# A change to a kernel

A Trainium2 kernel in Tile. Each change is traced through the code before it is run; then its result is given, and at the end why.

## The inputs

From the reference program:

~~~python
D_MODEL = 1024
BATCH = 1
SEQ = 256
DEPTH = 1
HEAD_DIM = 64
DIL_GROUPS = ((128, 1), (512, 4), (2048, 16))
A_HEADS_PER_GROUP = 4
A_HEADS = A_HEADS_PER_GROUP * len(DIL_GROUPS)
A_OUT = A_HEADS_PER_GROUP * HEAD_DIM
B_HEADS = 4
B_V_DIM = 2 * HEAD_DIM
B_OUT = B_HEADS * B_V_DIM
C_HEADS = 4
C_OUT = C_HEADS * HEAD_DIM
IDX_HEADS = 8
IDX_DIM = 64
TOPK_MAX = 256
D_FF = 2816
NUM_BUCKETS = 32
MAX_DISTANCE = 2048
BIAS_HEADS = A_HEADS + B_HEADS + C_HEADS
Q_BLOCK = 128
RMS_EPS = 1e-6
A_QKV_COLS = 3 * A_HEADS * HEAD_DIM
B_QK_COLS = 4 * B_HEADS * HEAD_DIM
B_V_COLS = B_HEADS * B_V_DIM
C_COLS = C_HEADS * HEAD_DIM + 2 * HEAD_DIM
IDX_COLS = IDX_HEADS * IDX_DIM + IDX_DIM + IDX_HEADS
GATE_COLS = 3 * D_MODEL
N_IN = A_QKV_COLS + B_QK_COLS + B_V_COLS + C_COLS + IDX_COLS + GATE_COLS
DEPTH_2 = 2
MEM_LEN = 256
MLA_HEADS = 8
MLA_NOPE = 64
MLA_ROPE = 32
MLA_V = 64
MLA_Q_RANK = 384
MLA_KV_RANK = 256
ROPE_BASE = 10000.0
NSA_HEADS = 8
NSA_KV_HEADS = 2
NSA_DH = 64
def setup_inputs(seed=0):
    out = dict(first_inputs(seed))
    for name, value in second_inputs(seed + 1).items():
        if name != "x":
            out[name + "_2"] = value
    return out
def setup_inputs(seed=0):
    import zlib
    import numpy as np
    out = dict(_drawn_inputs(seed))
    spreads = {}
    factors = {'diff_lambda': 6.145,
     'ffn2_norm': 3.001,
     'ln_in_g_2': 2.715,
     'ln_mem_g_2': 8.0,
     'ln_mem_b_2': 5.563,
     'mla_cq_g_2': 8.0,
     'mla_ckv_g_2': 8.0,
     'nsa_pe_k_2': 8.0,
     'nsa_w1_k_2': 3.304,
     'nsa_b1_k_2': 8.0,
     'nsa_w2_k_2': 3.446,
     'nsa_pe_v_2': 8.0,
     'nsa_b1_v_2': 8.0,
     'ffn_conv_b_2': 6.474}
    for name, (base, spread) in spreads.items():
        noise = np.random.default_rng([zlib.crc32(name.encode()), seed]).standard_normal(out[name].shape)
        drawn = base * np.exp(spread * noise) if base else spread * noise
        out[name] = __import__('jax').numpy.asarray(drawn.astype(out[name].dtype))
    for name, factor in factors.items():
        out[name] = (out[name] * factor).astype(out[name].dtype)
    return out
~~~

## The kernel

This version passes the check below. Parts that the changes do not touch are left out, as marked.

~~~python
import math
from contextlib import ExitStack
import numpy as np
import concourse.bacc as bacc
import concourse.bass as bass
import concourse.tile as tile
from concourse import bass_utils, mybir
F32 = mybir.dt.float32
F32R = mybir.dt.float32r
BF16 = mybir.dt.bfloat16
AF = mybir.ActivationFunctionType
ALU = mybir.AluOpType
AX = mybir.AxisListType.X
S = 256
D = 1024
DFF = 2816
NEG = -float(2.0 ** 100)
SENT = -3.0e38
ALPHA = 4.0 ** 0.25
DIL = ((128, 1), (512, 4), (2048, 16))
P = 128
NRAW, NSPLIT, NPT, CV = 2, 4, 4, 512
def cols(*rs):
    return np.concatenate([np.arange(a, b) for a, b in rs])
def weight_plan():
# ... lines 26 to 48 left out
    for l in range(2):
        L = str(l)
# ... lines 51 to 63 left out
def pack_weight(inp, entry):
# ... lines 65 to 75 left out
    for g in groups:
        wg = w[:, g].reshape(nk, P, len(g))
        for k in range(0, nk, kc):
            p = np.ascontiguousarray(wg[k:k + kc].transpose(1, 0, 2))
            n = p.shape[1] * p.shape[2]
            info.append((off, n, p.shape[2]))
            off += p.size
            flat.append(p.reshape(-1))
    return np.concatenate(flat), info
VEC = ["ffn1_norm", "mix_norm", "ffn2_norm", "ln_in_g_2", "ln_in_b_2", "ln_mem_g_2", "ln_mem_b_2"]
VEC_L = ["ln1_g_2", "ln1_b_2", "ln2_g_2", "ln2_b_2", "ln3_g_2", "ln3_b_2"]
def rel_bucket(dist):
    n = np.maximum(dist, 0)
    nf = np.maximum(n, 1).astype(np.float32)
    large = 16 + (np.log(nf / np.float32(16)) / np.float32(math.log(128)) * np.float32(16)).astype(np.int32)
    return np.where(n < 16, n, np.minimum(large, 31))
def shape_constants():
# ... lines 93 to 95 left out
    dist = u - 127
    onehot = np.zeros((32, 4, 384), np.float32)
    neg = np.zeros((20, 384), np.float32)
    for g, (w, d) in enumerate(DIL + ((S, 1),)):
        ok = (dist >= 0) & (dist <= w) & (dist % d == 0)
        onehot[rel_bucket(dist)[ok], g, u[ok]] = 1.0
        neg[4 * g:4 * g + 4 if g < 3 else 20, ~ok] = NEG
    c["onehot"] = onehot
    c["uneg"] = neg
    p = np.arange(P)[:, None]
    j = np.arange(256)[None, :]
    rel = P + p - j
    c["causal"] = np.where(rel >= 0, 0.0, NEG).astype(np.float32)
    ang = np.arange(S, dtype=np.float32)[:, None] * (
        np.float32(10000.0) ** (-np.arange(0, 32, 2, dtype=np.float32) / np.float32(32)))[None, :]
    cs, sn = np.cos(ang), np.sin(ang)
    rope = np.concatenate([cs, cs, -sn, sn], axis=1).astype(np.float32)
    c["rope"] = np.ascontiguousarray(rope.reshape(2, P, 64).transpose(1, 0, 2))
    t = np.arange(S)
    vrow = (t >= 31).astype(np.float32).reshape(2, P).T
    blk = (np.arange(P)[:, None] // 16 == np.arange(8)[None, :]).astype(np.float32)
    c["misc"] = np.ascontiguousarray(np.concatenate([vrow, blk], axis=1))
    import ml_dtypes
    slopes = 2.0 ** -(np.arange(8) + 1.0)
# ... lines 120 to 122 left out
    cend = 16 * n + 31
    tt = np.arange(S).reshape(2, P).T
    dc = tt[:, :, None, None] - cend
    cmp = np.where((dc >= 0) & (n < 15), -slopes[None, None, :, None] * dc, NEG)
# ... lines 127 to 131 left out
def pack(inp):
    arrays, where = {}, {}
    arrays["x"] = inp["x"].reshape(2, P, D)
    arrays["mem"] = inp["mem_2"].reshape(2, P, D)
    for name, entry in weight_plan().items():
        arrays["w_" + name], where[name] = pack_weight(inp, entry)
    rows = [inp[v].reshape(D) for v in VEC]
    for l in range(2):
        rows += [inp[v][l] for v in VEC_L]
    arrays["vec"] = np.stack(rows)
    arrays["rel_bias"] = inp["rel_bias"]
    arrays["dlam"] = inp["diff_lambda"].reshape(1, 256)
    qk = inp["qk_gain"].reshape(6, 64).T
# ... lines 145 to 156 left out
        lps.append(np.concatenate(parts, axis=1))
# ... lines 158 to 166 left out
class Kern:
    def __init__(self, tc, ctx, a, where):
        self.tc, self.nc, self.a, self.where = tc, tc.nc, a, where
        nc = self.nc
        pool = lambda n, b=1, **k: ctx.enter_context(tc.tile_pool(name=n, bufs=b, **k))
# ... lines 172 to 177 left out
        self.X = [self.act.tile([P, D], F32, name=f"X{t}") for t in range(2)]
        self.xT = [self.act.tile([P, 8, S], F32R, name="xT" + x) for x in "hl"]
        nc.sync.dma_start(self.X[0], a["x"][0])
        self.ident = self.const("ident", [P, P], F32)
        self.mhalf = self.cst.tile([P, 16], F32, name="mhalf")
# ... lines 183 to 185 left out
    def gain_first(self, wk):
        nc, v = self.nc, self.a["vec"]
        row = wk.tile([1, D], F32, name="row", bufs=1)
        nc.sync.dma_start(row, bass.AP(tensor=v.tensor, offset=v.offset, ap=[[0, 1], [1, D]]))
        ones = wk.tile([1, P], F32, name="ones", bufs=1)
        nc.vector.memset(ones, 1.0)
        g = [self.acc() for n in range(2)]
        for n in range(2):
            nc.tensor.matmul(g[n], ones, row[:, n * 512:n * 512 + 512], start=True, stop=True)
        return g
    def const(self, name, shape, dt, pool=None):
        t = (pool or self.cst).tile(shape, dt, name="c_" + name)
        self.nc.sync.dma_start(t, self.a["c_" + name])
        return t
    def acc(self, shape=(P, 512)):
        return self.ps.tile(list(shape), F32, name="acc", tag="acc", bufs=4)
    def mm(self, shape=(P, 512)):
        return self.ps.tile(list(shape), F32, name="mm", tag="mm", bufs=2)
    def tp(self, shape=(P, 512)):
        return self.ps.tile(list(shape), F32, name="tp", tag="tp", bufs=2)
    def small(self, n, name="sm"):
        return self.sm.tile([P, n], F32, name=name, tag=f"sm{n}")
    def later(self, f):
        if f is not None:
            self.deferred.append(f)
    def flush(self):
        fs, self.deferred = self.deferred, []
        for f in fs:
            f()
    def fill(self, n=1):
        for _ in range(n):
            if self.jobs:
                self.jobs.pop(0)()
    def weave(self, gens, fills=(), skew=0):
        gens, fills = list(gens), list(fills)
        total, done, used = 3 * len(gens), 0, 0
        live = []
        def stage(g):
            nonlocal done, used
            ok = next(g, None) is not None
            done += 1
            while used < len(fills) and used * total < done * len(fills):
                fills[used]()
                used += 1
            return ok
        for i in range(len(gens) + skew):
            if i < len(gens):
                stage(gens[i])
            if i >= skew:
                while stage(gens[i - skew]):
                    pass
        while used < len(fills):
            fills[used]()
            used += 1
    def piece(self, name, i, pool=None):
        nc = self.nc
        off, n, width = self.where[name][i]
        src = self.a["w_" + name]
        raw = self.wp.tile([P, 2048], F32, name="wraw", tag="wraw", bufs=NRAW)
        hi, lo = [(pool or self.wp).tile([P, 2048], F32R, name="w" + x, tag="w" + x, bufs=2 if pool else NSPLIT)
                  for x in ("hi", "lo")]
        cut = n // 2 if name == "ffn1_gu" and i < 2 else n
        for j in range(0, n, cut):
            nc.sync.dma_start(raw[:, j:j + cut],
                              bass.AP(tensor=src.tensor, offset=src.offset + off + j, ap=[[n, P], [1, cut]]))
        for j in range(0, n, CV):
            e = min(n, j + CV)
            self.split(hi[:, j:e], lo[:, j:e], raw[:, j:e])
        v = lambda z: z[:, :n].rearrange("p (c n) -> p c n", n=width)
        return v(hi), v(lo)
    def product(self, out, pairs, first=True, last=True):
        n = len(pairs)
        for i, (x, y) in enumerate(((0, 0), (0, 1), (1, 0))):
            for j, (L, R) in enumerate(pairs):
                self.nc.tensor.matmul(out, L[x], R[y], start=first and i == j == 0, stop=last and i == 2 and j == n - 1)
    def split(self, hi, lo, src):
        self.nc.scalar.activation(hi, src, AF.Copy)
        self.nc.vector.tensor_tensor(lo, src, hi, op=ALU.subtract)
    def gain(self, i):
        g = self.act.tile([P, D], F32, name="gain", tag="gain", bufs=2)
        v = self.a["vec"]
        self.nc.sync.dma_start(g, bass.AP(tensor=v.tensor, offset=v.offset + i * D, ap=[[0, P], [1, D]]))
        return g
    def power(self, src, scale, eps):
        n = src.shape[-1]
        v = self.small(n, "pv")
        self.nc.vector.tensor_scalar(v, src, scale, eps, op0=ALU.mult, op1=ALU.add)
        r = self.small(n, "pr")
        self.nc.gpsimd.tensor_tensor(r, v, self.mhalf[:, :n], op=ALU.pow)
        return r
    def rms_x(self, t, g):
        nc = self.nc
        xn = self.tmp.tile([P, D], F32, name="xn", tag="xn")
        ss = self.small(1, "ss")
        nc.scalar.activation(xn, self.X[t], AF.Square, accum_out=ss)
        r = self.power(ss, 1.0 / D, 1e-6)
        for j in range(2):
            sl = slice(j * 512, j * 512 + 512)
            nc.vector.scalar_tensor_tensor(xn[:, sl], self.X[t][:, sl], r, g[j], op0=ALU.mult, op1=ALU.mult)
        return xn
    def layer_norm(self, x, g, b):
        nc = self.nc
        st = self.sm.tile([P, 2, 6], F32, name="st", tag="st")
# ... lines 289 to 298 left out
    def transpose(self, src, n):
        p = self.tp((P, n, P))
        for c in range(n):
            self.nc.tensor.transpose(p[:, c], src[:, c * P:(c + 1) * P], self.ident)
        return p
    def to_xT(self, t, src, dst=None):
        hi, lo = self.half(dst or self.xT, t)
        for j in range(2):
            p = self.transpose(src[:, j * 512:j * 512 + 512], 4)
            self.split(hi[:, j * 4:j * 4 + 4], lo[:, j * 4:j * 4 + 4], p)
    def half(self, xT, t):
        return [z[:, :, t * P:t * P + P] for z in xT]
    def hand_over(self, srcs, fills=1, both=False):
        self.to_xT(0, srcs[0])
        self.fill(fills)
        if both:
            self.to_xT(1, srcs[1])
        else:
            self.later(lambda: self.to_xT(1, srcs[1]))
    def units(self, name, xT, evac, groups=None, kp=2, outer="g"):
        info = self.where[name]
        ws = {}
        def unit(g, t):
            for gg in ([g] if outer == "g" else range(len(info) // kp)):
                if gg not in ws:
                    ws[gg] = [self.piece(name, gg * kp + k) for k in range(kp)]
            w = ws[g]
            width = info[g * kp][2]
            kc = info[g * kp][1] // width
            ps = self.mm()
            for k in range(kp):
                self.product(ps[:, :width], [([z[:, k * kc + c, t * P:t * P + P] for z in xT], [z[:, c] for z in w[k]])
                                             for c in range(kc)], k == 0, k == kp - 1)
            self.flush()
            self.later(evac(g, t, ps[:, :width]))
        gs = range(len(info) // kp) if groups is None else groups
        order = [(g, t) for g in gs for t in range(2)] if outer == "g" else [(g, t) for t in range(2) for g in gs]
        return [lambda g=g, t=t: unit(g, t) for g, t in order]
    def unitsT(self, name, xT, evac, groups=None):
        def unit(g):
            w = self.piece(name, g)
            ps = self.mm((P, 2, S))
            for f in range(2):
                self.product(ps[:, f], [([z[:, k, f * P:f * P + P] for z in w], [z[:, k] for z in xT]) for k in range(8)])
            self.flush()
            self.later(evac(g, ps))
        return [lambda g=g: unit(g) for g in (range(len(self.where[name])) if groups is None else groups)]
    def run(self, us):
        for u in us:
            u()
    def down_units(self, name, hT, accs, wk):
        pieces = {}
        def run(t, *chunks):
            for i in chunks:
                if i not in pieces:
                    pieces[i] = self.piece(name, i, wk)
            for i, n in [(i, n) for i in chunks for n in range(2)]:
                w = pieces[i]
                self.product(accs[t][n], [(hT(t, i, c), [z[:, c, n * 512:n * 512 + 512] for z in w]) for c in range(2)],
                             i == 0, i == 10)
        return run
    def swiglu(self, f, wk, norm, extra={}):
        nc = self.nc
        accs = [[self.acc() for n in range(2)] for t in range(2)]
        H, W = {}, {}
        def up(t, i):
            if i not in W:
                W[i] = [self.piece(f + "_gu", i * 2 + k) for k in range(2)]
            w = W[i]
            ps = self.mm()
            for k in range(2):
                self.product(ps, [([z[:, 4 * k + c, t * P:t * P + P] for z in self.xT], [z[:, c] for z in w[k]])
                                  for c in range(4)], k == 0, k == 1)
            self.flush()
            th = wk.tile([P, 256], F32, name="th", tag="th")
            nc.scalar.activation(th, ps[:, :256], AF.Tanh, scale=0.5)
            h1 = wk.tile([P, 256], F32, name="h1", tag="h1")
            nc.vector.scalar_tensor_tensor(h1, th, 1.0, ps[:, :256], op0=ALU.add, op1=ALU.mult)
            h2 = wk.tile([P, 256], F32, name="h2", tag="h2")
            nc.vector.tensor_tensor(h2, h1, ps[:, 256:], op=ALU.mult)
            def turn():
                p = self.transpose(h2, 2)
                hh, hl = H[t, i] = [wk.tile([P, 2, P], F32R, name="h" + x, tag=f"h{x}{t}", bufs=3) for x in "hl"]
                self.split(hh, hl, p)
            self.later(turn)
        dn = self.down_units(f + "_dn", lambda t, i, c: [z[:, c] for z in H[t, i]], accs, wk)
        def resid(t):
            for n in range(2):
                sl = slice(n * 512, n * 512 + 512)
                nc.vector.scalar_tensor_tensor(self.X[t][:, sl], accs[t][n], 0.25, self.X[t][:, sl],
                                               op0=ALU.mult, op1=ALU.add)
            return norm(t)
        for i in range(11):
            up(0, i)
            up(1, i)
            if i in extra:
                extra[i]()
            if i:
                dn(0, i - 1)
                if i < 10:
                    dn(1, i - 1)
        self.flush()
        dn(0, 10)
        r0 = resid(0)
        dn(1, 9, 10)
        return r0, resid(1)
    def softmax_rows(self, ps, n, p, sums):
        nc = self.nc
        nm = self.small(4, "nm")
        nc.vector.tensor_reduce(nm[:, :n], ps, axis=AX, op=ALU.max, negate=True)
        for h in range(n):
            nc.scalar.activation(p[:, h], ps[:, h], AF.Exp, bias=nm[:, h:h + 1], accum_out=sums[:, h:h + 1])
    def softmax_biased(self, ps, tabs, p, sums):
        nc = self.nc
        nm = self.small(4, "nm")
        for h, tab in enumerate(tabs):
            self.add_max(p[:, h], ps[:, h], tab, nm[:, h:h + 1])
        for h in range(len(tabs)):
            nc.scalar.activation(p[:, h], p[:, h], AF.Exp, scale=-1.0, bias=nm[:, h:h + 1], accum_out=sums[:, h:h + 1])
    def add_max(self, out, ps, tab, nm):
        self.nc.vector.tensor_tensor_reduce(out=out, in0=ps, in1=tab, scale=-1.0, scalar=-SENT, op0=ALU.add, op1=ALU.min,
                                            accum_out=nm)
    def p_transposed(self, p, n, wk, on_act=False):
        nc = self.nc
        pt = wk.tile([P, 4, P], F32, name="pt", tag="pt", bufs=NPT)
        t = self.transpose(p, n)
        if on_act:
            nc.scalar.activation(pt[:, :n], t, AF.Copy)
        else:
            nc.vector.tensor_copy(pt[:, :n], t)
        return pt
    def qk_norm(self, ps, nh, wk):
        nc = self.nc
        q = wk.tile([P, 512], F32, name="qn", tag="w2k", bufs=4)
        w = q[:, :nh * 64].rearrange("p (h e) -> p h e", e=64)
        nc.scalar.activation(q[:, :nh * 64], ps, AF.Square)
        ss = self.small(8, "ss8")
        nc.vector.tensor_reduce(ss[:, :nh], w, axis=AX, op=ALU.add)
        r = self.power(ss[:, :nh], 1.0 / 64, 1e-6)
        nc.vector.tensor_tensor(w, ps.rearrange("p (h e) -> p h e", e=64), r[:, :, None].to_broadcast([P, nh, 64]),
                                op=ALU.mult)
        return q
    def bias_tables(self, wk):
        nc = self.nc
        rb = wk.tile([32, 20], F32, name="rb")
        nc.sync.dma_start(rb, self.a["rel_bias"])
        big = wk.tile([P, 8, 384], F32, name="big", tag="late")
        oh = big[:32, :4]
        nc.sync.dma_start(oh, self.a["c_onehot"])
        self.udram = self.tc.dram_tile([20, 384], F32, name="udram")
        for i, (lo, hi) in enumerate(((0, 4), (4, 8), (8, 12), (12, 20))):
            p = self.tp()
            nc.tensor.matmul(p[:hi - lo, :384], rb[:, lo:hi], oh[:, i], start=True, stop=True)
            u, n = big[:8, 4 + i % 2], big[:8, 6 + i % 2]
            nc.sync.dma_start(n[:hi - lo], self.a["c_uneg"][lo:hi])
            nc.vector.tensor_tensor(u[:hi - lo], p[:hi - lo, :384], n[:hi - lo], op=ALU.add)
            nc.sync.dma_start(self.udram[lo:hi], u[:hi - lo])
    def bias_load(self, wk, sets):
        u = self.udram
        tab = wk.tile([P, 6, S], F32, name="btab", tag="btab", bufs=2)
        at = 0
        for first, step, n in sets:
            self.nc.sync.dma_start(tab[:, at:at + n], bass.AP(tensor=u.tensor, offset=u.offset + first * 384,
                                                              ap=[[1, P], [step * 384, n], [1, S]]))
            at += n
        return tab
    def mixer_setup(self, wk):
        nc, a = self.nc, self.a
        self.causal = self.const("causal", [P, S], F32, wk)
        qkg = self.qkg = wk.tile([P, 7], F32, name="qkg")
        nc.sync.dma_start(qkg, a["qkg"])
        nc.vector.tensor_scalar(qkg[:, 0:6:2], qkg[:, 0:6:2], 0.125, None, op0=ALU.mult)
        nc.vector.tensor_scalar(qkg[:, 6:7], qkg[:, 6:7], 0.8, None, op0=ALU.mult)
        dl = wk.tile([P, 512], F32, name="dl", tag="w2k", bufs=4)
        d = a["dlam"]
        nc.sync.dma_start(dl[:, :S], bass.AP(tensor=d.tensor, offset=d.offset, ap=[[0, P], [1, S]]))
        dp = dl[:, 256:384].rearrange("p (i e) -> p i e", i=2)
        dv = dl[:, :256].rearrange("p (i j e) -> p i j e", i=2, j=2)
        nc.vector.tensor_tensor(dp, dv[:, :, 0], dv[:, :, 1], op=ALU.mult)
        de = wk.tile([P, 2], F32, name="de")
        nc.vector.tensor_reduce(de, dp, axis=AX, op=ALU.add)
        nc.scalar.activation(de, de, AF.Exp)
        nlam = self.nlam = wk.tile([P, 1], F32, name="nlam")
        nc.vector.tensor_tensor(nlam, de[:, 1:2], de[:, 0:1], op=ALU.subtract)
        nc.vector.tensor_scalar(nlam, nlam, -(0.8 - 0.6 * math.exp(0.0)), None, op0=ALU.add)
        self.bias_tables(wk)
    def mixer(self, wk, norm):
        nc, a = self.nc, self.a
        xT, qkg = self.xT, None
        cb = wk.tile([P, 8, S], F32, name="cb", tag="cb")
        widx = wk.tile([P, 2, 8], F32, name="widx")
        va = wk.tile([P, 2, 768], F32, name="va")
        vb = wk.tile([P, 2, 512], F32, name="vb")
        vc = wk.tile([P, 2, 64], F32, name="vc")
        oa = wk.tile([P, 2, 256], F32, name="oa")
        oc = wk.tile([P, 2, 256], F32, name="oc")
        th = wk.tile([P, 2, 2 * D], F32, name="th")
        selb = [wk.tile([P, S], BF16, name=f"selb{t}") for t in range(2)]
        def scaled(dst, src, c):
            nc.scalar.activation(dst, src, AF.Identity, scale=self.qkg[:, c:c + 1])
        def ev_idx(g_, t, ps):
            q = wk.tile([P, 512], F32, name="qi", tag="w2k", bufs=4)
            nc.scalar.activation(q, ps, AF.Copy)
            def turn():
                p = self.transpose(q, 4)
                nc.vector.tensor_copy(cb[:, 0:4, t * P:t * P + P], p)
            return turn
        def ev_c(g_, t, ps):
            q = self.qk_norm(ps[:, :320], 5, wk)
            dup = wk.tile([P, 4, 64], F32, name="dup", tag="dup")
# ... lines 509 to 512 left out
            def turn():
                p = self.tp((P, 4, P))
                for c in range(2):
                    nc.tensor.transpose(p[:, c], q[:, c * P:c * P + P], self.ident)
                    nc.tensor.transpose(p[:, 2 + c], dup[:, 2 * c:2 * c + 2], self.ident)
                sl = slice(t * P, t * P + P)
                scaled(cb[:, 5:7, sl], p[:, 0:2], 4)
                scaled(cb[:, 7, sl], p[:, 2], 5)
                nc.vector.tensor_copy(cb[:, 4, sl], p[:, 3])
            return turn
        def ev_aqk(g_, t, ps):
            q = self.qk_norm(ps, 8, wk)
            def turn():
                p = self.transpose(q, 4)
                sl = slice(t * P, t * P + P)
                nq = min(max(6 - 4 * g_, 0), 4)
                if nq:
                    scaled(qka[:, g_ * 4:g_ * 4 + nq, sl], p[:, :nq], 0)
                if nq < 4:
                    nc.vector.tensor_scalar(qka[:, g_ * 4 + nq:g_ * 4 + 4, sl], p[:, nq:], self.qkg[:, 1:2], None,
                                            op0=ALU.mult)
            return turn
        def ev_v(g_, t, ps):
            dst = (va[:, t, :512], va[:, t, 512:], vb[:, t])[g_]
            nc.scalar.activation(dst, ps, AF.Copy)
        def nk(t):
            return (256, 0) if t else (128, 128)
        def rev(n):
            return slice(n - 1, None, -1)
        def index(t):
            n, c0 = nk(t)
            nh = 512 // n
            w = wk.tile([P, S], F32, name="sc", tag="sc", bufs=2)[:, :n]
            for k0 in range(0, 4, nh):
                pss = [self.acc((P, nh, n)) for i in range(2)]
                for c in range(nh):
                    for i in range(2):
                        h = slice(i * 64, i * 64 + 64)
                        nc.tensor.matmul(pss[i][:, c], cb[h, k0 + c, t * P:t * P + P], cb[h, 4, :n],
                                         start=True, stop=True)
                for i in range(2):
                    r = wk.tile([P, 512], F32, name="rl", tag="w2k", bufs=4).rearrange("p (c k) -> p c k", k=n)
                    nc.scalar.activation(r, pss[i], AF.Relu, scale=0.125 * 8 ** -0.5)
                    for c in range(nh):
                        k = 2 * (k0 + c) + i
                        nc.vector.scalar_tensor_tensor(w, r[:, c], widx[:, t, k:k + 1],
                                                       self.causal[:, c0:] if k == 0 else w, op0=ALU.mult, op1=ALU.add)
                yield 1
            for i in range(8):
                top = self.small(8, "top")
                nc.vector.max(top, w)
                nc.vector.match_replace(w, top, w, SENT)
            nc.vector.tensor_scalar(selb[t][:, :n], w, -1e38, NEG, op0=ALU.is_gt, op1=ALU.mult)
        def attend_c(t, bias):
            n, c0 = nk(t)
            pss = [self.acc((P, 2, n)) for i in range(2)]
            for i in range(2):
                for h in range(2):
                    nc.tensor.matmul(pss[i][:, h], self.identb, selb[t][:, :n], start=h == 0, stop=False)
            for h in range(2):
                for i in range(2):
                    sl = slice(i * 64, i * 64 + 64)
                    nc.tensor.matmul(pss[i][:, h], cb[sl, 5 + h, t * P:t * P + P], cb[sl, 7, :n], start=False, stop=h == 1)
            pr, ris = [], []
            for i in range(2):
                p = wk.tile([P, 512], F32, name="pc", tag="w2k", bufs=4)
                sums = self.small(4, "sums")
                self.softmax_biased(pss[i], [bias[:, 2 * h + i, rev(n)] for h in range(2)],
                                    p[:, :2 * n].rearrange("p (h k) -> p h k", k=n), sums)
                ri = self.small(4, "ri")
                nc.vector.reciprocal(ri[:, :2], sums[:, :2])
                pr.append(p)
                ris.append(ri)
            yield 1
            pts = [self.p_transposed(p, 2 * n // P, wk) for p in pr]
            yield 1
            for i in range(2):
                o = self.tp((P, 2, 64))
                for h in range(2):
                    for k in range(n // P):
                        nc.tensor.matmul(o[:, h], pts[i][:, h * (n // P) + k], vc[:, k], start=k == 0, stop=k == n // P - 1)
                nc.vector.tensor_tensor(oc[:, t].rearrange("p (h i e) -> p i h e", i=2, e=64)[:, i], o,
                                        ris[i][:, :2, None].to_broadcast([P, 2, 64]), op=ALU.mult)
        def attend_a(s0, t, bias):
# ... lines 597 to 599 left out
            for g0, g1 in banks:
                for i in range(2):
                    pss[i].append(self.acc((P, g1 - g0, n)))
                for gg in range(g0, g1):
                    for i in range(2):
                        sl = slice(i * 64, i * 64 + 64)
                        c = 2 * gg + s0 // 2
                        nc.tensor.matmul(pss[i][-1][:, gg - g0], qka[sl, c, t * P:t * P + P], qka[sl, 6 + c, :n],
                                         start=True, stop=True)
            prs, ris = [], []
            for i in range(2):
                pr = self.tmp.tile([P, D], F32, name="pa", tag="xn")
# ... lines 612 to 614 left out
                for b, (g0, g1) in enumerate(banks):
                    self.add_max(flat[b].rearrange("p (g k) -> p g k", k=n), pss[i][b], bias[:, i, g0:g1, rev(n)],
                                 mx[:, b:b + 1])
                if t:
                    nc.vector.tensor_tensor(mx[:, 0:1], mx[:, 0:1], mx[:, 1:2], op=ALU.min)
                for b, f in enumerate(flat):
                    nc.scalar.activation(f, f, AF.Exp, scale=-1.0, bias=mx[:, 0:1], accum_out=sums[:, b:b + 1])
                if t:
                    nc.vector.tensor_tensor(sums[:, 0:1], sums[:, 0:1], sums[:, 1:2], op=ALU.add)
# ... lines 624 to 626 left out
                ris.append(ri)
            yield 1
            nch = 3 * n // P
            pts = [[self.p_transposed(prs[i][:, k0 * P:], min(4, nch - k0), wk, k0 == 4) for k0 in range(0, nch, 4)]
                   for i in range(2)]
            yield 1
            for i in range(2):
                o = self.tp((P, 64))
                for k in range(nch):
                    gg, kt = divmod(k, n // P)
# ... lines 637 to 639 left out
                nc.vector.tensor_scalar(oa[:, t, (s0 + i) * 64:(s0 + i) * 64 + 64], o, ris[i], None, op0=ALU.mult)
        idx = self.units("in_idx", xT, ev_idx)
        idx[0]()
        self.mixer_setup(wk)
        qka = wk.tile([P, 12, S], F32, name="qka", tag="late")
        idx[1]()
        self.run(self.units("in_c", xT, ev_c))
        fills = self.units("in_aqk", xT, ev_aqk) + self.units("in_v", xT, ev_v)
        self.run(fills[:2])
        self.weave([index(0), index(1)], fills[2:5])
        bias = self.bias_load(wk, [(16, 1, 4)])
        self.weave([attend_c(0, bias), attend_c(1, bias)], fills[5:])
        bt = wk.tile([P, 8, S], F32, name="bt", tag="cb")
        def ev_bqk(g_, t, ps):
            q = self.qk_norm(ps, 8, wk)
            def turn():
                p = self.transpose(q, 4)
                scaled(bt[:, g_ * 4:g_ * 4 + 4, t * P:t * P + P], p, 2 + g_)
            return turn
        late = {}
        def ev_gate(g_, t, ps):
            i, n = divmod(g_, 2)
            dst = late["y"][:, t, n * 512:n * 512 + 512] if i == 2 else th[:, t, i * D + n * 512:i * D + n * 512 + 512]
            nc.scalar.activation(dst, ps, AF.Tanh, scale=0.5)
        fills = self.units("in_bqk", xT, ev_bqk) + self.units("in_gate", xT, ev_gate)
        for i, s in enumerate((0, 2)):
            bias = self.bias_load(wk, [(s, 4, 3), (s + 1, 4, 3)])
            bias = bias.rearrange("p (s g) k -> p s g k", s=2)
            self.weave([attend_a(s, 1, bias), attend_a(s, 0, bias)], fills[6 * i:6 * i + 6])
        fills = fills[12:]
        l = wk.tile([P, 3 * D], F32, name="late", tag="late")
        ob = l[:, :D].rearrange("p (t c) -> p t c", t=2)
        y = late["y"] = l[:, D:].rearrange("p (t c) -> p t c", t=2)
        def attend_b(h0, t, bias):
            n, c0 = nk(t)
            pss = [self.acc((P, 2, n)) for i in range(2)]
            for m in range(2):
                for i in range(2):
                    sl = slice(i * 64, i * 64 + 64)
                    c = m * 2 + h0 // 2
                    nc.tensor.matmul(pss[i][:, m], bt[sl, c, t * P:t * P + P], bt[sl, 4 + c, :n], start=True, stop=True)
            ws = []
            for i in range(2):
                p = wk.tile([P, 512], F32, name="pb", tag="w2k", bufs=4)
                pm = p[:, :2 * n].rearrange("p (m k) -> p m k", k=n)
                sums = self.small(4, "sums")
                self.softmax_biased(pss[i], [bias[:, h0 + i, rev(n)]] * 2, pm, sums)
                ri = self.small(4, "ri")
                nc.vector.reciprocal(ri[:, :2], sums[:, :2])
# ... lines 689 to 702 left out
        def turn_ac(t):
            hi, lo = self.half(xT, t)
            p = self.tp((P, 4, P))
            for c in range(2):
                nc.tensor.transpose(p[:, c], oa[:, t, c * P:c * P + P], self.ident)
                nc.tensor.transpose(p[:, 2 + c], oc[:, t, c * P:c * P + P], self.ident)
            self.split(hi[:, 0:4], lo[:, 0:4], p)
# ... lines 710 to 723 left out
        def turn_b(t):
            hi, lo = self.half(xT, t)
            sq = wk.tile([P, 512], F32, name="sq", tag="w2k", bufs=4)
# ... lines 727 to 732 left out
            def turn():
                p = self.transpose(ob[:, t], 4)
                g = self.qkg[:, 6:7]
                nc.scalar.activation(hi[:, 4:8], p, AF.Identity, scale=g)
                nc.vector.scalar_tensor_tensor(lo[:, 4:8], p, g, hi[:, 4:8], op0=ALU.mult, op1=ALU.subtract)
            return turn
        bias = self.bias_load(wk, [(12, 1, 4)])
        self.weave([attend_b(0, 0, bias), attend_b(2, 0, bias)], fills)
        wb = {}
        def branch_b(n, t):
            if n not in wb:
                wb[n] = self.piece("br_b", n)
            yy = y[:, t, n * 512:n * 512 + 512]
            ps = self.mm()
            self.product(ps, [([z[:, 4 + c, t * P:t * P + P] for z in xT], [z[:, c] for z in wb[n]]) for c in range(4)])
            self.flush()
            b = th[:, t, D + n * 512:D + n * 512 + 512]
            nc.vector.scalar_tensor_tensor(b, b, 1.0, ps, op0=ALU.add, op1=ALU.mult)
            nc.vector.tensor_tensor(yy, yy, b, op=ALU.add)
        for t in range(2):
            turn_ac(t)
        fills = [lambda n=n, t=t: branch_ac(n, t) for n in range(2) for t in range(2)]
# ... lines 755 to 762 left out
        def ev(n, t, ps):
            xs = self.X[t][:, n * 512:n * 512 + 512]
            nc.vector.scalar_tensor_tensor(xs, ps, 0.5, xs, op0=ALU.mult, op1=ALU.add)
            if n == 1:
                res.append(norm(t))
# ... lines 768 to 775 left out
    def out_norm(self, name, add, norm):
        res = []
        def ev(n, t, ps):
            add(t, n, ps, self.X[t][:, n * 512:n * 512 + 512])
            if n == 1:
                res.append(norm(t))
        self.run(self.units(name, self.xT, ev))
        return res
    def layer_params(self, l, wk):
        nc = self.nc
        lp = wk.tile([P, 263], F32, name="lp")
        nc.sync.dma_start(lp, self.a["lpar"][l][:, :263])
        self.cqg, self.ckvg, self.b1 = lp[:, 0:3], lp[:, 3:5], lp[:, 5:7]
        self.pe = lp[:, 7:71].rearrange("p (s h i) -> p s h i", s=2, h=2)
        self.w2k, self.w2v = lp[:, 71:199], lp[:, 199:263]
    def memory_units(self, l, memT, wk):
        nc = self.nc
        kv = self.kv[l] = self.tc.dram_tile([P, 8, 512], F32, name=f"kv{l}")
        def keep(i, ps):
            s = wk.tile([P, 512], F32, name="kvs", tag="kvs", bufs=2)
            nc.scalar.activation(s, ps, AF.Copy)
            nc.sync.dma_start(kv[:, i], s)
        us = self.unitsT(f"xk{l}", memT, lambda g, ps: keep(g, ps.rearrange("p f s -> p (f s)")))
        return us + self.units(f"xv{l}", memT, lambda g, t, ps: keep(4 + 2 * t + g, ps))
    def nsa_mla(self, l, wk, fills):
        nc, a = self.nc, self.a
        xT = self.xT
# ... lines 803 to 805 left out
        nqT = wk.tile([P, 4, S], F32, name="nqT")
        skT = [wk.tile([P, S], F32, name=f"skT{i}") for i in range(2)]
        sv = [wk.tile([P, 2, P], F32, name=f"sv{i}") for i in range(2)]
        cT = wk.tile([P, 2, 5, S], F32R, name="cT", tag="ct")
        cT = [cT[:, x] for x in range(2)]
        kr = wk.tile([P, 2, 32], F32, name="kr")
        gate = wk.tile([P, 2, 24], F32, name="gate")
        kc2 = wk.tile([P, 2, 2, 15, 16], F32, name="kc2", tag="kc")
        om = [self.tmp.tile([P, D], F32, name="om", tag="xn") for t in range(2)]
        def rotate(dst, src, t, nh):
            C = rope[:, t, None, 0:32].to_broadcast([P, nh, 32])
            m = wk.tile([P, 4, 32], F32, name="rot", tag="rot", bufs=2)[:, :nh]
            w = wk.tile([P, 4, 32], F32, name="rot2", tag="rot2", bufs=2)[:, :nh]
            nc.vector.tensor_tensor(w, src, C, op=ALU.mult)
            for i in range(2):
                sn = rope[:, t, None, 32 + i * 16:48 + i * 16].to_broadcast([P, nh, 16])
                nc.vector.tensor_tensor(m[:, :, i * 16:i * 16 + 16], src[:, :, 16 - i * 16:32 - i * 16], sn, op=ALU.mult)
            nc.vector.tensor_tensor(dst, w, m, op=ALU.add)
        def latent(t, ps, n, g, c0):
            q = wk.tile([P, 512], F32, name="lat", tag="w2k", bufs=4)
# ... lines 826 to 829 left out
            def turn():
                p = self.transpose(q, n)
                for c in range(n):
                    hi, lo = [z[:, c0 + c, t * P:t * P + P] for z in cT]
                    nc.scalar.activation(hi, p[:, c], AF.Identity, scale=g[:, c:c + 1])
                    nc.vector.scalar_tensor_tensor(lo, p[:, c], g[:, c:c + 1], hi, op0=ALU.mult, op1=ALU.subtract)
            return turn
        def ev_tok(g, t, ps):
            if g == 0:
                nc.scalar.activation(sv[0][:, t], ps[:, 384:512], AF.Copy)
                return latent(t, ps[:, :384], 3, self.cqg, 0)
            turn = latent(t, ps[:, :256], 2, self.ckvg, 3)
            nc.scalar.activation(sv[1][:, t], ps[:, 288:416], AF.Copy)
            nc.scalar.activation(gate[:, t], ps[:, 416:440], AF.Tanh, scale=0.5)
            rotate(kr[:, t:t + 1], ps[:, None, 256:288], t, 1)
            nc.vector.tensor_scalar(gate[:, t], gate[:, t], 0.5, 0.5, op0=ALU.mult, op1=ALU.add)
            return turn
# ... lines 847 to 861 left out
        def ev_uq(g, t, ps):
            if t == 0:
                qT[g] = wk.tile([96, 4, S], F32, name="qT", tag="qT")
            q = wk.tile([P, 4, 96], F32, name="q96", tag="q96", bufs=3)
# ... lines 866 to 868 left out
            def turn():
                p = self.tp((96, 4, P))
                for h in range(4):
                    nc.tensor.transpose(p[:, h], q[:, h], self.ident)
                nc.scalar.activation(qT[g][:, :, t * P:t * P + P], p, AF.Copy, scale=96 ** -0.5)
            return turn
        wkv = []
        def ukv(g, t):
# ... lines 877 to 879 left out
            if t == 0:
                kT[g] = wk.tile([96, 4, S], F32, name="kT", tag="kT")
                vm[g] = wk.tile([P, 2, 4, 64], F32, name="vm", tag="vm")
# ... lines 883 to 886 left out
            k = wk.tile([P, 4, 96], F32, name="k96", tag="q96", bufs=3)
# ... lines 888 to 891 left out
            def turn():
                p = self.tp((96, 4, P))
                for h in range(4):
                    nc.tensor.transpose(p[:, h], k[:, h], self.ident)
                nc.vector.tensor_copy(kT[g][:, :, t * P:t * P + P], p)
            self.later(turn)
        def pv(o, pt, nh, n, v):
            for h in range(nh):
                for k in range(n // P):
                    nc.tensor.matmul(o[:, h], pt[:, h * (n // P) + k], v(k, h), start=k == 0, stop=k == n // P - 1)
        def attend_mla(g, t, h0):
# ... lines 903 to 907 left out
            p = wk.tile([P, 512], F32, name="pm", tag="w2k", bufs=4)
# ... lines 909 to 920 left out
        def weigh(t, o, f, r0, nh, first):
            dst = om[t][:, 512:].rearrange("p (g r e) -> p g r e", g=2, e=64)[:, :, r0:r0 + nh]
            fb = f[:, :, :, None].to_broadcast([P, 2, nh, 64])
            if first:
                nc.vector.tensor_tensor(dst, o, fb, op=ALU.mult)
            else:
                m = wk.tile([P, 512], F32, name="wo", tag="w2k", bufs=4)
                m = m[:, :nh * P].rearrange("p (g r e) -> p g r e", g=2, e=64)
                nc.vector.tensor_tensor(m, o, fb, op=ALU.mult)
                nc.gpsimd.tensor_tensor(dst, dst, m, op=ALU.add)
        def gates(t, b, r0, nh):
            return gate[:, t].rearrange("p (g r b) -> p b g r", g=2, b=3)[:, b, :, r0:r0 + nh]
        def attend_nsa(t, r0, b):
# ... lines 934 to 944 left out
            for i in range(2):
                p = wk.tile([P, 512], F32, name="pm", tag="w2k", bufs=4)
# ... lines 947 to 960 left out
        def compress():
            hid = wk.tile([P, 2, 2, 16], F32, name="hid")
            tmp = wk.tile([P, 2, 2, 16], F32, name="hidt")
            raw = wk.tile([32, 2, P], F32, name="hraw")
            nc.vector.memset(hid, 0.0)
            for s in range(2):
                w1 = self.wp.tile([P, 2048], F32, name="w1", tag="wraw", bufs=NRAW)
# ... lines 968 to 986 left out
            kcmp = wk.tile([P, 2, 16], F32, name="kcmp")
            nc.vector.tensor_copy(kcmp, ps)
            rep = wk.tile([P, 2, 4, 16], F32, name="rep")
# ... lines 990 to 993 left out
            vbd = wk.tile([P, 8, 64], F32, name="vbd", tag="kc")
# ... lines 995 to 997 left out
        def attend_cmp(t):
# ... lines 999 to 1007 left out
            p = wk.tile([P, 8, 16], F32, name="pcm", tag="pcm", bufs=2)
# ... lines 1009 to 1032 left out
        fills = list(fills)
# ... lines 1034 to 1043 left out
    def memory_attend(self, l, wk, fills):
        nc, xT = self.nc, self.xT
        kv = wk.tile([P, 8, 512], F32, name="kv")
# ... lines 1047 to 1049 left out
        qT = wk.tile([P, 8, S], F32, name="xqT")
        us = self.unitsT(f"xq{l}", xT, lambda g, ps: nc.scalar.activation(qT[:, 2 * g:2 * g + 2], ps, AF.Copy,
                                                                          scale=0.0625) and None)
        def attend(h0, t):
# ... lines 1054 to 1058 left out
            p = wk.tile([P, 2, S], F32, name="px", tag="w2k", bufs=4)
# ... lines 1060 to 1078 left out
    def conv_ffn(self, l, cw, wk, norm):
        nc, xT = self.nc, self.xT
        accs = [[self.acc() for n in range(2)] for t in range(2)]
        H = {}
        def ev(j, ps):
            us = [wk.tile([P, S], F32, name=n, tag=n) for n in ("ug", "ua")]
# ... lines 1085 to 1093 left out
            th = wk.tile([P, S], F32, name="th", tag="th")
# ... lines 1095 to 1097 left out
            hh, hl = H[j] = [wk.tile([P, S], F32R, name="h" + x, tag="h" + x, bufs=6) for x in "hl"]
# ... lines 1099 to 1101 left out
        def resid(t):
            for n in range(2):
                xs = self.X[t][:, n * 512:n * 512 + 512]
                nc.vector.scalar_tensor_tensor(xs, xs, ALPHA, accs[t][n], op0=ALU.mult, op1=ALU.add)
            return norm(t)
        turned = [self.tp((P, 2, S)) for j in range(2)]
        def ev_x(g_, t, ps):
            u = wk.tile([P, 512], F32, name="ux", tag="ux")
            nc.scalar.activation(u, ps, AF.Copy)
            def turn():
                for j in range(2):
                    for f in range(2):
                        c = (2 * f + j) * P
                        nc.tensor.transpose(turned[j][:, f, t * P:t * P + P], u[:, c:c + P], self.ident)
                    if t == 1:
                        ev(j, turned[j])
            return turn
        up = self.unitsT(f"up{l}", xT, lambda g, ps: ev(g + 2, ps))
        self.run(self.units(f"ux{l}", xT, ev_x))
        for i in range(1, 11):
            up[2 * i - 2]()
# ... lines 1123 to 1130 left out
def deep(nc):
    return lambda t, n, ps, xs: nc.vector.scalar_tensor_tensor(xs, xs, ALPHA, ps, op0=ALU.mult, op1=ALU.add)
def program(tc, a, where, out, upto=99):
    nc = tc.nc
    with ExitStack() as ctx:
        K = Kern(tc, ctx, a, where)
        def rms(i):
            g = K.gain(i).rearrange("p (n w) -> n p w", n=2)
            return lambda t: K.rms_x(t, g)
        def ln(i):
            g, b = K.gain(i), K.gain(i + 1)
            return lambda t: K.layer_norm(K.X[t], g, b)
        def stop(n):
            if upto == n:
                K.flush()
                for t in range(2):
                    nc.sync.dma_start(out[t], K.X[t])
            return upto <= n
        with tc.tile_pool(name="f1", bufs=2) as wk:
            g = K.gain_first(wk)
            nc.sync.dma_start(K.X[1], a["x"][1])
            K.hand_over([K.rms_x(t, g) for t in range(2)])
            K.hand_over(K.swiglu("ffn1", wk, rms(1)))
        K.identb = K.const("identb", [P, P], BF16)
        if stop(1):
            return
        with tc.tile_pool(name="mx", bufs=1) as wk:
            K.hand_over(K.mixer(wk, rms(2)))
        if stop(2):
            return
        b2 = ctx.enter_context(tc.tile_pool(name="b2", bufs=1))
        K.rope = K.const("rope", [P, 2, 64], F32, b2)
        K.misc = K.const("misc", [P, 10], F32, b2)
        K.alibi = K.const("alibi", [P, 8, S], BF16, b2)
        K.alicmp = K.const("alicmp", [P, 2, 8, 16], BF16, b2)
        K.maskb = K.const("maskb", [P, S], BF16, b2)
        K.kv = {}
        memT = [b2.tile([P, 8, S], F32R, name="mT" + x) for x in "hl"]
        with tc.tile_pool(name="f2", bufs=2) as wk:
            g, b = K.gain(5), K.gain(6)
            extra = {}
            for t in range(2):
                m = K.tmp.tile([P, D], F32, name="mem", tag="xn")
                nc.sync.dma_start(m, a["mem"][t])
                extra[2 * t + 1] = lambda m=m: K.layer_norm(m, g, b)
                extra[2 * t + 2] = lambda t=t, m=m: K.to_xT(t, m, memT)
            mem = [K.memory_units(l, memT, b2) for l in range(2)]
            K.jobs = mem[0]
            if upto == 3:
                K.swiglu("ffn2", wk, lambda t: None, extra)
                stop(3)
                return
            K.hand_over(K.swiglu("ffn2", wk, ln(3), extra))
        if stop(4):
            return
        for l in range(2):
            with tc.tile_pool(name=f"nm{l}", bufs=1) as w:
                keep = 0 if l == 0 else 1
                fills = K.jobs[:len(K.jobs) - keep]
                K.jobs = K.jobs[len(fills):] or mem[1]
                om = K.nsa_mla(l, w, fills)
                K.to_xT(0, om[0])
                K.later(lambda: K.to_xT(1, om[1]))
# ... lines 1194 to 1196 left out
            with tc.tile_pool(name=f"xa{l}", bufs=1) as w:
# ... lines 1198 to 1201 left out
            with tc.tile_pool(name=f"ff{l}", bufs=2) as w:
                cw = w.tile([P, 4, 44], F32, name="cw", bufs=1)
# ... lines 1204 to 1209 left out
                    def last(t):
                        norm(t)
                        nc.sync.dma_start(out[t], K.X[t])
# ... lines 1213 to 1215 left out
def build(arrays, where, upto=99):
    nc = bacc.Bacc("TRN2", target_bir_lowering=False, num_devices=1)
    a = {k: nc.dram_tensor(k, v.shape, mybir.dt.from_np(v.dtype), kind="ExternalInput").ap() for k, v in arrays.items()}
    out = nc.dram_tensor("out", (2, P, D), F32, kind="ExternalOutput").ap()
    with tile.TileContext(nc) as tc:
        program(tc, a, where, out, upto)
    return nc
def kernel(**inputs):
    inp = {k: np.asarray(v) for k, v in inputs.items()}
    arrays, where = pack(inp)
    nc = build(arrays, where)
    res = bass_utils.run_bass_kernel_spmd(nc, [arrays], core_ids=[0])
    return res.results[0]["out"].reshape(1, S, D)
~~~

## The check

Each version is built for the chip and then run in the instruction-level simulator with its race detector on. The run must end, and the outputs must be finite and agree with the reference within bounds. A version can fail by a data race, a semaphore race, a deadlock, NaN or inf, wrong values, a read of memory that it has not written, or a refusal by the build. The simulator fills memory that was never written with NaN and refuses most reads of bytes that still belong to an earlier tile. Tile gives a tile its slot at its first write; tiles of one tag take their slots in the order in which the code first writes them, while other ready work may be reordered; a deadlock over slots is found when the kernel is built.

## Change 1, to the kernel above

~~~diff
--- before.py
+++ after.py
@@ -100,7 +100,7 @@
         ok = (dist >= 0) & (dist <= w) & (dist % d == 0)
         onehot[rel_bucket(dist)[ok], g, u[ok]] = 1.0
         neg[4 * g:4 * g + 4 if g < 3 else 20, ~ok] = NEG
-    c["onehot"] = onehot
+    c["onehot"] = np.ascontiguousarray(onehot.transpose(1, 0, 2).reshape(P, 384))
     c["uneg"] = neg
     p = np.arange(P)[:, None]
     j = np.arange(256)[None, :]
@@ -216,9 +216,9 @@
         for _ in range(n):
             if self.jobs:
                 self.jobs.pop(0)()
-    def weave(self, gens, fills=(), skew=0):
+    def weave(self, gens, fills=(), skew=0, stages=3):
         gens, fills = list(gens), list(fills)
-        total, done, used = 3 * len(gens), 0, 0
+        total, done, used = stages * len(gens), 0, 0
         live = []
         def stage(g):
             nonlocal done, used
@@ -440,19 +440,21 @@
         return q
     def bias_tables(self, wk):
         nc = self.nc
-        rb = wk.tile([32, 20], F32, name="rb")
-        nc.sync.dma_start(rb, self.a["rel_bias"])
-        big = wk.tile([P, 8, 384], F32, name="big", tag="late")
-        oh = big[:32, :4]
+        rb = wk.tile([P, 20], F32, name="rb", bufs=1)
+        nc.vector.memset(rb, 0.0)
+        big = wk.tile([P, 3, 384], F32, name="big", bufs=1)
+        oh, u, n = big[:, 0], big[:20, 1], big[:20, 2]
         nc.sync.dma_start(oh, self.a["c_onehot"])
+        nc.sync.dma_start(n, self.a["c_uneg"])
         self.udram = self.tc.dram_tile([20, 384], F32, name="udram")
         for i, (lo, hi) in enumerate(((0, 4), (4, 8), (8, 12), (12, 20))):
-            p = self.tp()
-            nc.tensor.matmul(p[:hi - lo, :384], rb[:, lo:hi], oh[:, i], start=True, stop=True)
-            u, n = big[:8, 4 + i % 2], big[:8, 6 + i % 2]
-            nc.sync.dma_start(n[:hi - lo], self.a["c_uneg"][lo:hi])
-            nc.vector.tensor_tensor(u[:hi - lo], p[:hi - lo, :384], n[:hi - lo], op=ALU.add)
-            nc.sync.dma_start(self.udram[lo:hi], u[:hi - lo])
+            nc.sync.dma_start(rb[i * 32:i * 32 + 32, lo:hi], self.a["rel_bias"][:, lo:hi])
+        yield
+        p = self.tp()
+        nc.tensor.matmul(p[:20, :384], rb, oh, start=True, stop=True)
+        nc.vector.tensor_tensor(u, p[:20, :384], n, op=ALU.add)
+        nc.sync.dma_start(self.udram, u)
+        yield
     def bias_load(self, wk, sets):
         u = self.udram
         tab = wk.tile([P, 6, S], F32, name="btab", tag="btab", bufs=2)
@@ -481,7 +483,6 @@
         nlam = self.nlam = wk.tile([P, 1], F32, name="nlam")
         nc.vector.tensor_tensor(nlam, de[:, 1:2], de[:, 0:1], op=ALU.subtract)
         nc.vector.tensor_scalar(nlam, nlam, -(0.8 - 0.6 * math.exp(0.0)), None, op0=ALU.add)
-        self.bias_tables(wk)
     def mixer(self, wk, norm):
         nc, a = self.nc, self.a
         xT, qkg = self.xT, None
@@ -562,6 +563,8 @@
                 top = self.small(8, "top")
                 nc.vector.max(top, w)
                 nc.vector.match_replace(w, top, w, SENT)
+                if i % 2:
+                    yield 1
             nc.vector.tensor_scalar(selb[t][:, :n], w, -1e38, NEG, op0=ALU.is_gt, op1=ALU.mult)
         def attend_c(t, bias):
             n, c0 = nk(t)
@@ -644,11 +647,11 @@
         qka = wk.tile([P, 12, S], F32, name="qka", tag="late")
         idx[1]()
         self.run(self.units("in_c", xT, ev_c))
-        fills = self.units("in_aqk", xT, ev_aqk) + self.units("in_v", xT, ev_v)
-        self.run(fills[:2])
-        self.weave([index(0), index(1)], fills[2:5])
+        fills = self.units("in_v", xT, ev_v)
+        self.run(fills[:1])
+        self.weave([index(0), index(1)], fills[1:], stages=6)
         bias = self.bias_load(wk, [(16, 1, 4)])
-        self.weave([attend_c(0, bias), attend_c(1, bias)], fills[5:])
+        self.weave([attend_c(0, bias), attend_c(1, bias)], self.units("in_aqk", xT, ev_aqk))
         bt = wk.tile([P, 8, S], F32, name="bt", tag="cb")
         def ev_bqk(g_, t, ps):
             q = self.qk_norm(ps, 8, wk)
@@ -1150,7 +1153,8 @@
             g = K.gain_first(wk)
             nc.sync.dma_start(K.X[1], a["x"][1])
             K.hand_over([K.rms_x(t, g) for t in range(2)])
-            K.hand_over(K.swiglu("ffn1", wk, rms(1)))
+            tables = K.bias_tables(wk)
+            K.hand_over(K.swiglu("ffn1", wk, rms(1), {i: lambda: next(tables) for i in (2, 5)}))
         K.identb = K.const("identb", [P, P], BF16)
         if stop(1):
             return
~~~

### Trace

**Step 1. The diff by hunk.**
- `shape_constants`: `c["onehot"]` goes from (32, 4, 384) to (128, 384).
- `weave`: new argument `stages`, which only sets `total`.
- `bias_tables`: becomes a generator with two yields. It has `rb` [128, 20], `big` [128, 3, 384] (both bufs=1), four small DMAs, one matmul into a `tp` bank, one add and one store to `udram`.
- `mixer_setup`: loses its call.
- `index`: four more yields, at i = 1, 3, 5, 7.
- `mixer`: `in_v` now runs first and around `index`. All of `in_aqk` runs inside the `attend_c` weave.
- `program`: `tables` is made in pool `f1` and advanced by `swiglu` at i = 2 and 5.

**Step 2. One-hot layout and the single matmul.** After the transpose and reshape, row 32·i + b holds bucket b of group i. `rb[i * 32:i * 32 + 32, lo:hi]` receives `rel_bias[:, lo:hi]`, and the rest of `rb` is zero from `nc.vector.memset(rb, 0.0)`. Output row h in lo:hi is therefore the sum over b of rel_bias[b, h] · onehot[b, i, u], as before. For h = 5, only rows 32 to 63 of column 5 are nonzero, which is group 1. `c_uneg` has 20 rows in the same order. The values are equal to the old ones.

**Step 3. Operands of the new block.** `rb` is [128, 20] and `oh` is [128, 384]. The output is 20 partitions × 1536 bytes, inside one 2 KiB bank. The add has one PSUM input and one SBUF input, starts at partition 0 and writes fp32 to SBUF. Its bytes are all written first: `oh` and `n` by DMA, `p` by a start=True matmul. The four DMAs into `rb` overlap the memset in bytes, and Tile tracks that write-after-write because all five name the same tile. Legal and ordered.

**Step 4. Does the generator finish?** `next(tables)` at i = 2 runs to the first yield. At i = 5 it runs the matmul, add and store up to the second yield. Both values of i are below 11, so `udram` is written before the mixer's first `bias_load`. The store covers [20, 384]. The largest read column is 127 + 255 = 382. `kv` is likewise a `dram_tile` made while one pool is open and read under later ones, so leaving `f1` does not end `udram`.

**Step 5. Slots in `f1`.** The four `acc` slots are held by the swiglu accumulators, and the hook takes only `tp` (2 slots). The turn before it, flushed in `up(1, 5)`, frees its `tp` tile after its split. For its data, the hook's matmul waits only for DMAs issued at i = 2 and the memset. No cycle is visible. `f1` grows by about 4.7 KiB: with weight pieces of 32 KiB, h tiles of 12, th/h1/h2 of 6 and row/ones of 4.5, it comes to about 59 KiB. `mx` already holds more: th 16, late 12, btab 12, cb 8, w2k 8, pt 8, va 6, vb 4 and others. Space is not the limit here.

**Step 6. `index` and its weave.** At t = 0, n = 128 and nh = 4, so there is 1 + 4 = 5 yields and 6 stage calls. At t = 1, n = 256 and nh = 2, giving 2 + 4 = 6 yields and 7 calls. That is 13 calls against `total` = 12. The guard `used < len(fills)` stops at five fills, so the mismatch only affects pacing. The pending `in_c` turn for t = 1 is flushed by `self.run(fills[:1])` before `index` reads `cb`. That closes it.

**Step 7. `in_v`.** There are three groups, so six units: one before the weave and five in it. `ev_v` returns None, so nothing of it is deferred. `va` and `vb` are complete before their readers.

**Step 8. `in_aqk` in the `attend_c` weave.** There are 3 groups × 2 halves = 6 units. `attend_c` has two yields, so 3 calls each and 6 in total. One fill follows each call, and the last unit (g = 2, t = 1) comes after the last stage. In `unit`, `self.flush()` comes before `self.later(evac(g, t, ps[:, :width]))`. That unit flushes the turn of (2, 0) and leaves its own turn deferred. The deferred turn is what writes `qka[:, 8:12, 128:256]`.

Question: what flushes it before `attend_a`? In the old order `fills[5:]` began with unit (2, 1) and then had six `in_v` units, the first of which flushed it. Those units now run earlier.

**Step 9. The following lines.** After the weave come `bt = wk.tile(...)`, `fills = self.units(...)`, which only builds lambdas, then `bias_load`, then `self.weave([attend_a(s, 1, bias), ...])`. None of these calls `flush`. In `weave`, `stage(gens[0])` first executes `next(g, None)`, and fills come only after it. So the first stage of `attend_a(0, 1, bias)` is emitted while the turn is still in `self.deferred`.

That stage issues `nc.tensor.matmul(..., qka[sl, c, t * P:t * P + P], qka[sl, 6 + c, :n], ...)` with c = 2·gg + 0, so 6 + c = 6, 8, 10, and n = 256. Chunk 6 was written by group 1. Chunks 8 and 10 belong to group 2, and their columns 128:256 are written only by the deferred turn. The first `in_bqk` fill would flush it after this stage. Lines 597 to 599 of `attend_a` are left out, and nothing printed there or around it flushes.

**Step 10. What those bytes hold.** `qka` is now the first tile of tag `late`, since `big` has left that tag. No earlier instruction in code order writes these columns of it. They are either never written or left over from a tile of an earlier pool. Tile derives dependencies from accesses recorded in code order, so it cannot make this read wait for a write that is emitted later. It would instead make the later write wait for the read. The read comes too early on every schedule.

**Step 11. The rest.** `attend_c` uses `cb`, `vc` and `selb`, which do not depend on the moved units. `bt` takes the `cb` slot only after `attend_c`'s reads, through the tag. Nothing else stands out.

**Step 12. Weighing.** The tables rewrite, the hook and the stage counts hold. The reordering removes the flush that completed `qka`, so the first long-half `attend_a` reads 128 columns of two key chunks that have no writer yet. This is certain, not a matter of timing. NaN in the scores would follow from the same read, but the read itself comes first. The forecast is a failure on a read of unwritten or stale bytes.

Verdict before the run: it reads memory that it has not written, or goes out of bounds (chance of passing: 4 in 100).

### Result

The version read memory that it had not written, or went out of bounds.

~~~text
RuntimeError: Attempt to read data for sbuf tensor qka_1794 (id: 266) accessed memory that's potentially conflicting with
  - big_479 (line 445, 
~~~

## Trying a fix

Steps 8 to 10 found this: qka_1794 is read by attend_a before its deferred turn is emitted, and big_479 (line 445) is the earlier tile on those bytes. The message is cut there. The repair must emit that turn before attend_a; a flush after the attend_c weave keeps the reordering.

~~~diff
--- before.py
+++ after.py
@@ -653,4 +653,5 @@
         bias = self.bias_load(wk, [(16, 1, 4)])
         self.weave([attend_c(0, bias), attend_c(1, bias)], self.units("in_aqk", xT, ev_aqk))
+        self.flush()
         bt = wk.tile([P, 8, S], F32, name="bt", tag="cb")
         def ev_bqk(g_, t, ps):
~~~

The flush emits the turn of unit (2, 1), so all 12 chunks of qka have both halves written before attend_a reads them. The turn takes one tp slot after attend_c has used its own, and its w2k tile is released by its transposes, so no cycle over slots appears. The remaining risk is a fault in the moved tables that the early stop hid, such as udram written in f1; the trace supports that part. Chance of passing: 91 in 100.

The patched version passed the check.

The run confirms that one flush after the weave suffices and shows no second fault. It cures: the last `in_aqk` turn is now emitted ahead of its readers. It gives up only the placing of a later unit's product between unit (2, 1) and that turn. No other place to mend shows in the printed lines. The rewritten tables, the hook and `stages=6` passed together, not each alone, and the patched version was not run on a chip.

## Why change 1 failed

The deciding rule is in the code: a turn must be flushed before the bytes that it writes are read, because Tile takes dependencies from accesses in the order in which the code makes them. `unit` leaves its own turn to the next flush. In the passing kernel the six `in_v` units behind unit (2, 1) protected these lines, the first of them by its flush. By the emission order in the code, a chip would also compute these scores from old bytes; not run.

The trace in hindsight. The forecast before the first run was right. Steps 8 and 9 decided it. One figure is false. Step 5 says "`f1` grows by about 4.7 KiB": `rb` takes 20 × 4 = 80 bytes and `big` 3 × 384 × 4 = 4608, together 4688 bytes, about 4.6 KiB; the sum of about 59 KiB stands. On step 10's alternative, "either never written or left over from a tile of an earlier pool", the message points to the second for at least part of the bytes read. The patched version keeps the rewritten tables, the hook and `stages=6`, and its pass agrees with steps 2 to 6. Step 9 rested in part on the omitted start of `attend_a`; the results bear it out.

To carry over. When units whose evacuation is deferred to the next unit's flush are reordered, find what flushes the last one, and check that it comes before the first stage that reads the bytes which its turn writes.
